# A change to a kernel

A Trainium2 kernel in Tile. Each change is traced through the code before it is run; then its result is given, and at the end why.

## The inputs

From the reference program:

~~~python
D_MODEL = 1024
BATCH = 1
SEQ = 256
DEPTH = 2
N_HEADS = 16
HEAD_DIM = 64
N_KV_HEADS = 4
ROT_DIM = HEAD_DIM // 4
ROPE_THETA = 500000.0
MOBA_BLOCK = 256
MOBA_TOPK = 3
MOBA_QCHUNK = 32
WINDOW = 128
D_FF = 2816
CONV_W = 3
N_A = DEPTH // 2
N_B = DEPTH - N_A
EPS = 1e-6
NEG = -1e30
DEPTH_2 = 1
N_MIXERS = 4
CHUNK = 64
CONV_K = 5
PLE_DIM = 256
GDN_QK_HEADS = 8
GDN_V_HEADS = 16
GDN_HEAD_DIM = 128
GDN_KEY_WIDTH = GDN_QK_HEADS * GDN_HEAD_DIM
GDN_VAL_WIDTH = GDN_V_HEADS * GDN_HEAD_DIM
GDN_CONV_CH = 2 * GDN_KEY_WIDTH + GDN_VAL_WIDTH
GDN_IN = GDN_CONV_CH + GDN_VAL_WIDTH + 4 * GDN_V_HEADS
M2_D_INNER = 2 * D_MODEL
M2_HEAD_DIM = 64
M2_HEADS = M2_D_INNER // M2_HEAD_DIM
M2_GROUPS = 4
M2_HEADS_PER_GROUP = M2_HEADS // M2_GROUPS
M2_STATE = 128
M2_CONV_CH = M2_D_INNER + 2 * M2_GROUPS * M2_STATE
M2_IN = M2_D_INNER + M2_CONV_CH + 2 * M2_HEADS
HG_EXPAND = 128
HG_HEADS = D_MODEL // HG_EXPAND
HG_WIDTH = HG_HEADS * HG_EXPAND
HG_IN = 5 * HG_WIDTH
GLA_HEADS = 4
def setup_inputs(seed=0):
    out = dict(first_inputs(seed))
    for name, value in second_inputs(seed + 1).items():
        if name != "x":
            out[name + "_2"] = value
    return out
def setup_inputs(seed=0):
    import zlib
    import numpy as np
    out = dict(_drawn_inputs(seed))
    spreads = {}
    factors = {'attn_norm': 8.0,
     'kv_norm': 7.343,
     'sinks_b': 33.605,
     'ffn_norm': 3.127,
     'conv_b': 5.176,
     'gdn_norm_w_2': 16.321,
     'moe_b_group_2': 64.0,
     'moe_b_router_2': 21.67}
    for name, (base, spread) in spreads.items():
        noise = np.random.default_rng([zlib.crc32(name.encode()), seed]).standard_normal(out[name].shape)
        drawn = base * np.exp(spread * noise) if base else spread * noise
        out[name] = jnp.asarray(drawn.astype(out[name].dtype))
    for name, factor in factors.items():
        out[name] = (out[name] * factor).astype(out[name].dtype)
    return out
~~~

## The kernel

This version passes the check below. Parts that the changes do not touch are left out, as marked.

~~~python
import math
from contextlib import ExitStack, contextmanager, nullcontext
from itertools import chain
from types import SimpleNamespace
import numpy as np
import concourse.bass as bass
import concourse.tile as tile
from concourse import mybir
from concourse.bass import ds
from concourse._compat import with_exitstack
F32 = mybir.dt.float32
F32R = mybir.dt.float32r
# ... lines 13 to 16 left out
PSUM = bass.MemoryType.PSUM
P = 128
T = 256
D = 1024
KD = D // P
# ... lines 22 to 68 left out
def tile_two_blocks(ctx: ExitStack, tc: tile.TileContext, A, out_ap):
    nc = tc.nc
    cp = ctx.enter_context(tc.tile_pool(name="cp", bufs=1))
    pk = ctx.enter_context(tc.tile_pool(name="pk", bufs=2))
    B = SimpleNamespace(few=2, n=0)
    B.dr = ctx.enter_context(tc.tile_pool(name="dr", bufs=1, space=bass.MemoryType.DRAM))
    by_tile = lambda name, *kinds: dict(reuse_waits="tile") if name in kinds else {}
    @contextmanager
    def weights(name, raw=4, parts=3, width=2048, piece=1024, pool=1 << 30):
        with ExitStack() as st:
            B.width, B.piece, B.pool, B.n = width, piece, pool, 0
            how = by_tile(name, "c", "d")
            raws = lambda: st.enter_context(tc.tile_pool(name="wr" + name, bufs=raw, **how))
            if name != "d":
                B.wr = raws()
            B.ws = st.enter_context(tc.tile_pool(name="ws" + name, bufs=parts, **how))
            if name == "d":
                B.wr = raws()
            yield
    @contextmanager
    def phase(name, acc=3):
        with ExitStack() as st:
            how = by_tile(name, "c", "d1", "d2", "e")
            B.wk = st.enter_context(tc.tile_pool(name="wk" + name, bufs=2, **how))
            if acc:
                B.pa = st.enter_context(tc.tile_pool(name="pa" + name, bufs=acc, space=PSUM, **how))
            B.pb = st.enter_context(tc.tile_pool(name="pb" + name, bufs=1, space=PSUM, **how))
            B.st = dict(tag="st")
            yield
    FIRST = (0, 2), (2, 5), (5, 8)
    fst = ctx.enter_context(ExitStack())
    fp = fst.enter_context(tc.tile_pool(name="fp", bufs=1))
    nv = cp.tile([P, 7, KD], F32, name="nv")
    nc.sync.dma_start(nv, A["norms"])
    x = cp.tile([P, KD, T], F32, name="x")
    for a, b in FIRST:
        nc.sync.dma_start(x[:, a:b], A["x"][:, a:b])
# ... lines 106 to 115 left out
    R = SimpleNamespace(gw=cp.tile([P, KD, 37], F32, name="gw"), row=cp.tile([P, 2, 36], F32, name="row"))
    kept = lambda sh=(4, T), ty=F32: cp.tile([P, *sh], ty, name="kept", tag="kept", bufs=3)
    def load_rest():
        nc.sync.dma_start(pos, A["positions"].to_broadcast([P, T]))
        nc.sync.dma_start(csts[0], A["cst0"])
        nc.sync.dma_start(cw, A["convs"])
        nc.sync.dma_start(sk, A["sinks"].to_broadcast([P, NH]))
        nc.sync.dma_start(ln, A["lns"])
    def late():
        nc.sync.dma_start(cw5, A["gconv"])
        nc.sync.dma_start(nw, A["gnorm"])
# ... lines 127 to 162 left out
    def wload(ap, n):
        for r0 in range(0, n, B.width):
            w = min(B.width, n - r0)
            raw = B.wr.tile([P, B.width], F32, name="raw", tag="raw")
            nc.sync.dma_start(raw[:, :w], ap[:, r0 : r0 + w])
            yield from parts_of(raw, w, r0)
    def parts_of(raw, w, r0=0):
        for a in range(0, w, B.piece):
# ... lines 171 to 173 left out
            B.hi = nc.scalar.activation(hi[:, :m], raw[:, a : a + m], AF.Copy)
# ... lines 175 to 180 left out
    def split(hi, lo, src):
        nc.scalar.activation(hi, src, AF.Copy)
        nc.vector.tensor_tensor(lo, src, hi.bitcast(F32), op=ALU.subtract)
    def mm3(ps, wh, wl, ah, al, first, last):
        nc.tensor.matmul(ps, wh, ah, start=first, stop=False, skip_group_check=True)
        nc.tensor.matmul(ps, wh, al, start=False, stop=False, skip_group_check=True)
        return nc.tensor.matmul(ps, wl, ah, start=False, stop=last, skip_group_check=True)
    @contextmanager
    def behind(*ins):
        with ExitStack() as st:
            for i in ins:
                st.enter_context(tc.issue_after(i.ins))
            yield
    def weave(*parts):
        parts = [[0, *p] for p in parts]
        while parts:
            p = min(parts, key=lambda p: p[0] / p[1])
            p[0] += 1
            if next(p[2], p) is p:
                parts.remove(p)
    def proj(*args, **kw):
        for _ in proj_steps(*args, **kw):
            pass
    def proj_steps(wname, chunk, nk, act, evac, m0=0, ps=None, ks=None, both=None):
# ... lines 205 to 210 left out
        for k0 in range(k1, k2, step):
            n = min(step, k2 - k0)
            plain = max(0, min(full.plain - k0, n)) if full else 0
            raw = B.wr.tile([P, B.width], F32, name="raw", tag="raw")
            nc.sync.dma_start(raw[:, : n * 256], A[wname][chunk][:, k0 * 256 : (k0 + n) * 256])
            if plain:
                rv = raw.rearrange("p (k c) -> p k c", c=256)
                for m in range(2):
                    for k in range(plain):
                        nc.tensor.matmul(ps[:, m], rv[:, k, m * P : (m + 1) * P], full.f[:, k0 + k], start=k0 + k == 0 and m == 0,
                                         stop=k0 + k == nk - 1, skip_group_check=True)
# ... lines 222 to 238 left out
    def proj_plain(wname, chunk, nk, act, evac, m0=0, ps=None, ks=None):
# ... lines 240 to 242 left out
        for k0 in range(k1, k2, 2):
            raw = B.wr.tile([P, 2, 256], F32, name="raw", tag="raw")
            nc.sync.dma_start(raw, A[wname][chunk][:, k0 * 256 : (k0 + 2) * 256].rearrange("p (k c) -> p k c", c=256))
            for m in range(2):
                for k in range(2):
                    nc.tensor.matmul(ps[:, m], raw[:, k, m * P : (m + 1) * P], act(k0 + k), start=k0 + k == 0 and m == 0,
                                     stop=k0 + k == nk - 1, skip_group_check=True)
# ... lines 250 to 254 left out
    def proj_tm(raw, act, evac, parts=None):
        pss = [B.pa.tile([P, T], F32, name="acc", tag="acc") for _ in range(2)]
# ... lines 257 to 272 left out
    class Sums:
# ... lines 274 to 288 left out
        def by_token(self):
            st = B.pb.tile([P, self.n, 2], F32, name="st", **B.st)
            for i in range(self.n):
                for t in range(2):
                    nc.tensor.matmul(st[:, i, t : t + 1], self.acc[:, i, t * P : (t + 1) * P], ones_d[:, 0:1],
                                     start=True, stop=True)
            return st
    def rsqrt(v, key=""):
# ... lines 297 to 303 left out
        for _ in range(3):
# ... lines 305 to 313 left out
    def rstd_cols(sums):
        st = sums.by_token()
        v = pk.tile([P, 2], F32, name="var", tag="var")
        nc.vector.tensor_scalar(v, st[:, 0], EPS, None, op0=ALU.add)
        return rsqrt(v)
    def rstd_rows(y):
        r = B.pb.tile([P, T], F32, name="rstd", **B.st)
# ... lines 321 to 324 left out
    def gained(src, gi):
        act = Act(2, KD)
        for _ in gained_steps(act.h, act.l, src, gi, act.f):
            pass
        return act
    def gained_steps(hi, lo, src, gi, full=None):
        for k in range(KD):
            g = nv[:, gi, k : k + 1]
            if full is not None and k < 2:
                nc.scalar.activation(full[:, k], src[:, k], AF.Copy, scale=g)
                continue
            h, l = (f(k) if callable(f) else f[:, k] for f in (hi, lo))
            nc.scalar.activation(h, src[:, k], AF.Copy, scale=g)
# ... lines 338 to 340 left out
    def tables(y):
        r = rstd_rows(y)
        ct, st = (B.wk.tile([P, 1, T], F32, name=n, bufs=1) for n in ("ropec", "ropes"))
        nc.vector.tensor_tensor(ct[:, 0], cosb, r, op=ALU.mult)
        nc.vector.tensor_tensor(st[:, 0], sinb, r, op=ALU.mult)
        return ct.to_broadcast([P, 2, T]), st.to_broadcast([P, 2, T])
# ... lines 347 to 356 left out
    def rope_to(dst, ps, tab):
        raw = B.wk.tile([P, 2, T], F32, name="qraw", tag="qraw")
        sw = B.wk.tile([P, 2, T], F32, name="qsw", tag="qsw")
        nc.scalar.activation(raw, ps, AF.Copy)
        nc.vector.stream_shuffle(sw, raw, SWAP)
        nc.vector.tensor_tensor(dst, raw, tab[0], op=ALU.mult)
        nc.vector.tensor_tensor(sw, sw, tab[1], op=ALU.mult)
        nc.vector.tensor_tensor(dst, dst, sw, op=ALU.add)
    def softmax_pair(q, k, mask, sinks):
        cut = ((0, 128), (128, 384))
        mm = B.wk.tile([P, 2, 2], F32, name="mm", tag="mm")
        both = B.pb.tile([P, 2, 512], F32, name="sc", tag="sc", bufs=2)
# ... lines 369 to 371 left out
        for s in sc:
            nc.tensor.matmul(edges(s), identr, edges(mask), start=True, stop=False, skip_group_check=True)
        for s, h in zip(sc, hs):
            nc.tensor.matmul(s[:, 0:128], q[h, 0:128], k[h, 0:128], start=False, stop=True, skip_group_check=True)
        for s, h in zip(sc, hs):
            nc.tensor.matmul(s[:, 128:384], q[h, 128:256], k[h, :], start=False, stop=True, skip_group_check=True)
# ... lines 378 to 399 left out
        for h in range(2):
            for i, (a, b) in enumerate(cut):
                if sinks is not None or i:
                    nc.vector.tensor_scalar(pr[:, h, a:b], pr[:, h, a:b], rs[:, h, i : i + 1], None, op0=ALU.mult)
                else:
                    nc.scalar.activation(pr[:, h, a:b], pr[:, h, a:b], AF.Copy, scale=rs[:, h, i : i + 1])
        return pr, both
    def attend_pair(pr, both, v0, v1, act, t):
        pts = B.wk.tile([P, 2, 384], F32, name="pts", tag="pts", bufs=2)
        for h in range(2):
            for b in range(3):
                nc.tensor.transpose(both[:, h, b * P : (b + 1) * P], pr[:, h, b * P : (b + 1) * P], ident)
            if h:
                nc.scalar.activation(pts[:, h], both[:, h, :384], AF.Copy)
# ... lines 414 to 416 left out
        for i, (v, b, first, last) in enumerate(((0, 0, True, True), (0, 1, True, False), (1, 2, False, True))):
            for h, vh in enumerate((v0, v1)):
                nc.tensor.matmul(o[h * HD : (h + 1) * HD, min(i, 1)], vh[v], pts[:, h, b * P : (b + 1) * P], start=first, stop=last,
                                 skip_group_check=True)
        by_tile = lambda x: x.rearrange("p (i c) -> p i c", c=P)
        if t < act.plain:
            nc.scalar.activation(by_tile(act.f[:, t]), o, AF.Copy)
# ... lines 424 to 430 left out
    def ffn(l, sums, hp):
# ... lines 432 to 458 left out
        nc.scalar.activation(r, rstd_rows(y), AF.Copy)
# ... lines 460 to 471 left out
    def gdn_gates(x):
        wab = B.wk.tile([P, KD, 64], F32, name="wab", tag="on", bufs=3)
        nc.scalar.dma_start(wab, A["w_ab"])
        dtb = B.wk.tile([P, 2, NHD], F32, name="dtb", bufs=1)
        nc.scalar.dma_start(dtb, A["gate_b"].to_broadcast([P, 2, NHD]))
        ps = B.pb.tile([P, 2, 64], F32, name="ab", **B.st)
# ... lines 478 to 504 left out
        po = B.pb.tile([P, 2, 3, NV], F32, name="offs", **B.st)
# ... lines 506 to 512 left out
        pg = B.pb.tile([P, T], F32, name="pg", **B.st)
# ... lines 514 to 529 left out
    def conv5(m, ps):
        u = B.wk.tile([P, T], F32, name="u", tag="u", bufs=3)
        wv = cw5[:, m, :]
        nc.scalar.activation(u, ps, AF.Copy, scale=wv[:, 2:3])
# ... lines 534 to 538 left out
    def inputs(G, project, kq, vt):
# ... lines 540 to 543 left out
        def run(steps):
            for i, _ in enumerate(steps):
# ... lines 546 to 548 left out
        def lengths(m, ps, j):
# ... lines 550 to 553 left out
            def sums():
                if not m:
                    ss.append(B.pb.tile([P, 2, 2], F32, name="ss", **B.tr))
# ... lines 557 to 578 left out
        def values(m, ps):
            u = conv5(16 + G.v0 + m, ps)
            silu2(u, u)
            def turn():
                tr = B.pb.tile([P, 2, P], F32, name="tr", **B.tr)
                for t in range(2):
                    nc.tensor.transpose(tr[:, t, :], u[:, t * P : (t + 1) * P], ident)
                nc.vector.tensor_tensor(G.vt[:, :, m], tr, G.kn[:, :, m // 2 : m // 2 + 1].to_broadcast([P, 2, P]), op=ALU.mult)
# ... lines 587 to 598 left out
    Gs = [Group(g) for g in range(4)]
    with phase("ab", 4), tc.tile_pool(name="hp", bufs=1) as hp, weights("ab", 3, 5, 2048, 512):
        B.st = dict(tag="sc", bufs=2)
        warm = B.wk.tile([P, 1], F32, name="warm", bufs=1)
        nc.vector.memset(warm, 0.0)
        nc.scalar.activation(warm, warm, AF.Copy)
        zeros = B.wk.tile([P, T], F32, name="zeros", tag="t")
        nc.vector.memset(zeros, 0.0)
        idle = B.pb.tile([P, 2, 512], F32, name="idle", **B.st)
        for _ in range(9):
            nc.tensor.matmul(idle[:, 0, :T], zeros[:, :P], zeros, start=True, stop=True)
        raw = B.wr.tile([P, 2048], F32, name="raw", tag="raw")
        for a, b in FIRST:
            nc.scalar.dma_start(raw[:, a * 256 : b * 256], A["w_v"][0][:, a * 256 : b * 256])
# ... lines 613 to 615 left out
        for _ in gained_steps(act.h, act.l, x, 0, act.f):
# ... lines 617 to 620 left out
        def fetch(c):
            raws.append(B.wr.tile([P, 2048], F32, name="raw", tag="raw"))
            nc.sync.dma_start(raws[-1], A["w_v"][c])
        fetch(1)
        nc.sync.dma_start(csts[1], A["cst1"])
        fetch(2)
        load_rest()
        for c in range(4):
            if c == 1:
                fetch(3)
            proj_tm(raws[c], act, lambda t, ps: nc.scalar.activation(block(t, c), ps, AF.Copy, scale=y[:, t : t + 1] if c == 3 else 1.0),
# ... lines 632 to 661 left out
        raw = B.wr.tile([P, 2048], F32, name="raw", tag="raw")
        nc.sync.dma_start(raw, A["w_kv"][1])
        proj_tm(raw, act, lambda t, ps: nc.scalar.activation(v1[:, t, :], ps, AF.Copy, scale=y[:, t : t + 1]))
        out = Act(2, KD)
        for c in range(4):
            q1 = B.wk.tile([P, 2, T], F32, name="q1", tag="qk")
            proj("w_q", c, KD, actq, None, both=lambda ps: rope_to(q1, ps, tab))
            for m in range(2):
                t = 2 * c + m
                kvp = t // 4
                heads = [4 * (2 * kvp + s) + t % 4 for s in range(2)]
                pr, both = softmax_pair(q1[:, m, :], k1[:, kvp, :], masks[1], [sk[:, h : h + 1] for h in heads])
                vs = [[v1[:, j, (2 * kvp + s) * HD : (2 * kvp + s + 1) * HD] for j in range(2)] for s in range(2)]
                attend_pair(pr, both, vs[0], vs[1], out, t)
        sums = Sums()
        for c in range(4):
# ... lines 678 to 683 stand in the diff
        nc.scalar.dma_start(R.br, A["b_route"].to_broadcast([P, 36]))
        yield
        gb = wk.tile([P, 2, 36, KD], F32, name="gbt", tag="KQ", bufs=1)
        for i, w in enumerate((R.gw[:, :, :36], gb[:, 1].rearrange("p c k -> p k c"))):
            nc.vector.tensor_tensor(w, wr, ln[:, 0, i, :, None].to_broadcast([P, KD, 36]), op=ALU.mult)
        nc.vector.memset(R.gw[:, :, 36:], 1.0 / D)
        yield
        nc.gpsimd.tensor_copy(gb[:, 0], R.gw[:, :, :36].rearrange("p k c -> p c k"))
        sums = wk.tile([P, 2, 36], F32, name="gbs", bufs=1)
        nc.vector.tensor_reduce(sums, gb, axis=AX.X, op=ALU.add)
        yield
        row = B.pb.tile([P, 2, 36], F32, name="gb", **tag)
        nc.tensor.matmul(row, con("ones"), sums, start=True, stop=True)
        nc.vector.tensor_copy(R.row, row)
        nc.vector.tensor_tensor(R.row[:, 1], R.row[:, 1], R.br, op=ALU.add)
    def route_logits(x, R, rt, ks):
        for t in range(2):
            for k in ks:
                nc.tensor.matmul(rt[:, t], x[:, k, t * P : (t + 1) * P], R.gw[:, k], start=k == 0 and t == 0, stop=k == KD - 1,
                                 skip_group_check=True)
    def token_norm(R, rt, stats):
        st = stats.by_token()
        m = pk.tile([P, 2, 2], F32, name="lnm", tag="lnm")
        mean, nm = m[:, 0], m[:, 1]
        v = pk.tile([P, 2], F32, name="var", tag="var")
        nc.vector.tensor_copy(mean, rt[:, :, 36])
        nc.vector.tensor_tensor(nm, mean, mean, op=ALU.mult)
        nc.vector.scalar_tensor_tensor(v, st[:, 0], LN_EPS, nm, op0=ALU.add, op1=ALU.subtract)
        r = rsqrt(v)
        nc.vector.scalar_tensor_tensor(nm, mean, -1.0, r, op0=ALU.mult, op1=ALU.mult)
        lg = cp.tile([P, 2, 36], F32, name="lg", tag="off")
        for t in range(2):
            nc.vector.scalar_tensor_tensor(lg[:, t], R.row[:, 0], nm[:, t : t + 1], R.row[:, 1], op0=ALU.mult, op1=ALU.add)
            nc.vector.scalar_tensor_tensor(lg[:, t], rt[:, t, :36], r[:, t : t + 1], lg[:, t], op0=ALU.mult, op1=ALU.add)
        return lg, r, nm
# ... lines 719 to 725 stand in the diff
            B.st = dict(tag="Y", bufs=2)
            wk = B.wk
            B.tr = dict(tag="tr")
            e.nw = nw
            e.W = gp.tile([P, 2, 2, 4, P], F32, name="W", tag="W")
            e.V = gp.tile([P, 2, 4, 64], F32, name="V")
            e.z16 = gp.tile([P, 16, 32], F32, name="z16")
            for t in (e.W, e.V, e.z16):
                nc.gpsimd.memset(t, 0.0)
            e.pick = gp.tile([P, P], F32R, name="pick")
            nc.gpsimd.tensor_copy(e.pick, ident)
            first = [gp.tile([P, 4, T], F32, name="first", tag="vt", bufs=4) for _ in range(2)]
            act = lambda k: first[k // 4][:, k % 4]
            for k in range(KD):
                nc.scalar.activation(act(k), x[:, k], AF.Copy, scale=nv[:, 5, k : k + 1])
            y = rstd_cols(sums)
            r = wk.tile([P, T], F32, name="r", bufs=1)
            nc.scalar.activation(r, rstd_rows(y), AF.Copy)
# ... lines 744 to 749 left out
            made = inputs(Gs[0], early, kept(), kept((2, 4, P)))
# ... lines 751 to 760 left out
            def solve(G):
                def put(h, o):
                    s = slice(h, h + 2)
                    nc.vector.scalar_tensor_tensor(G.z[:, s], o, e.nw, G.z[:, s], op0=ALU.mult, op1=ALU.mult)
                yield from gdn_invert(G, e)
                yield from gdn_solve(G, e, put)
# ... lines 767 to 771 left out
            def gates(*gs):
                for G in gs:
                    G.z = kept() if G.g < 3 else gp.tile([P, 4, T], F32, name="z", tag="vt", bufs=4)
                    yield from sigma(G, project)
            for g in range(4):
                work = [((18, 18, 19, 17)[g], decays(Gs[g]))]
                if g:
                    work.append(((0, 26, 23, 31)[g], solve(Gs[g - 1])))
                if g < 3:
                    work.append(((24, 16, 16)[g], later(Gs[g + 1]) if g else chain(made, later(Gs[1]))))
                if g in (1, 2):
                    work.append((11, gates(Gs[g - 1])))
                if g == 3:
                    work.append((16, gates(*Gs[2:])))
                weave(*work)
# ... lines 787 to 791 left out
            def finish():
                for c in range(4):
                    yield from wout(c, 12, 16)
                    route_logits(x, R, rt[0], seen[:-2])
                    del seen[:-2]
                route_logits(x, R, rt[0], seen)
            for G in Gs[:3]:
                small = G.g < 2
                G.oh = gp.tile([P, 4, T], F32R, name="oh", tag="kq", bufs=2) if small else kept(ty=F32R)
                G.ol = gp.tile([P, 4, T], F32R, name="ol", tag="vt", bufs=4) if small else kept(ty=F32R)
                split(G.oh, G.ol, G.z)
            act = [lambda k: Gs[k // 4].oh[:, k % 4], lambda k: Gs[k // 4].ol[:, k % 4]]
            acc = [B.pa.tile([P, 2, T], F32, name="acc", tag="acc") for _ in range(3)]
            acc.append(B.pb.tile([P, 2, T], F32, name="acc4", tag="gr", bufs=2))
            def wout(c, k1, k2):
# ... lines 807 to 813 stand in the diff
            R.lg, R.r, R.nm = token_norm(R, rt[0], stats)
    def gdn_decays(G, e):
        wk = B.wk
        for n in range(2):
            kk = G.kq[:, n, :]
            KQ = wk.tile([P, 2, 2, 3, P], F32, name="KQ", tag="KQ", bufs=1)
            for j, src in enumerate((kk, G.kq[:, 2 + n, :])):
                gr = B.pb.tile([P, 4, P], F32, name="gr", tag="gr", bufs=2)
                for t in range(2):
                    nc.tensor.matmul(gr[:, 2 * t : 2 * t + 2], kk[:, t * P : (t + 1) * P], src, start=True, stop=True)
                sign = 1.0 if j else -1.0
                for to, blk in ((KQ[:, 1, j, 0:2], gr[:, 0:2]), (KQ[:, 0, j, 1:3], gr[:, 2:4]),
                                (KQ.rearrange("p d j b c -> p (d j b) c")[:, 3 * j : 3 * j + 9 : 8], gr[:, 0::3])):
                    nc.scalar.activation(to, blk, AF.Copy, scale=sign)
            for d in range(2):
                for j in range(2):
                    v = KQ[:, 1 - d, j, 0::2]
                    nc.gpsimd.affine_select(out=v, in_=v, pattern=[[0, 2], [-1 if d else 1, P]], compare_op=ALU.is_gt,
                                            fill=0.0, base=1, channel_multiplier=1 if d else -1)
# ... lines 833 to 835 left out
            for hl in range(2):
                v = 2 * n + hl
                bc = B.pb.tile([P, 2, T], F32, name="bc", tag="gr", bufs=2)
# ... lines 839 to 856 left out
    def gdn_blocks(G, e):
        wk = B.wk
# ... lines 859 to 864 left out
        for c in range(4):
            s = band(c)
            for n in range(2):
                blk = lambda d: G.PA[n][s, :, d, 0, :].rearrange("p h (b c) -> p b h c", c=128)[:, 0::2, :, s]
                nc.vector.transpose(pt[s, :, 1, 2 * n : 2 * n + 2, :], blk(1))
                nc.scalar.activation(pt[s, :, 0, 2 * n : 2 * n + 2, :], blk(0), AF.Copy)
# ... lines 871 to 890 left out
    def gdn_invert(G, e):
        wk = B.wk
        pr = G.pr.rearrange("p t d h c -> p (t d h) c")
        new = lambda name: B.pb.tile([P, 512], F32, name=name, tag="Y", bufs=2)
# ... lines 895 to 898 left out
        pq = pl.rearrange("p t d h c -> p (t d h) c")
        zp = new("zp")[:, :256].rearrange("p (q c) -> p q c", c=16)
        for q in range(16):
            for c in range(4):
                s = band(c)
                nc.tensor.matmul(zp[s, q], G.pt[s, q], pq[s, q, 0:16], start=True, stop=True, tile_position=(32 * c, 32 * c))
            if q % 2 == 2 - 1:
                yield
        nc.scalar.activation(e.z16[:, :, 0:16], zp, AF.Copy)
# ... lines 908 to 917 left out
        for c in range(4):
            s = band(c)
            nc.scalar.activation(W[s, :, 0, :, s], G.pr[s, :, 0], AF.Copy)
# ... lines 921 to 939 left out
        nc.scalar.activation(zs, zp, AF.Copy)
# ... lines 941 to 952 left out
        for i, (d, a, b) in enumerate(pairs):
            dst, src = W[band(a), :, d, :, band(b)], wp[band(a)]
            nc.scalar.activation(dst, src, AF.Copy) if i % 2 else nc.vector.tensor_copy(dst, src)
        yield
        half = (slice(0, 64), slice(64, 128))
        eight = lambda x: x.rearrange("p (t h c) -> p t h c", t=2, h=4)
        zq = eight(new("zq"))
        for t, h in th:
            for a in range(2):
                b = 1 - a
                nc.tensor.matmul(zq[half[b], t, h, :], pa(h)[half[a], a, 0, t * 256 + 64 * b : t * 256 + 64 * b + 64],
                                 e.V[half[a], t, h, :], start=True, stop=True)
# ... lines 965 to 967 left out
        nc.scalar.activation(zt, zq, AF.Copy)
        wq = eight(new("wq"))
        for t, h in th:
            for a in range(2):
                b = 1 - a
                nc.tensor.matmul(wq[half[a], t, h, :], zt[half[b], t, h, :], W[half[b], t, a, h, half[b]], start=True, stop=True)
            if (t * 4 + h) % 8 == 8 - 1:
                yield
        nc.scalar.activation(W[half[0], :, 0, :, half[1]], wq[half[0]], AF.Copy)
        nc.vector.tensor_copy(W[half[1], :, 1, :, half[0]], wq[half[1]])
        yield
    def gdn_solve(G, e, put):
        wk = B.wk
        hds = [(i % 2, 1 - i // 2) for i in range(4)]
        new = lambda name: wk.tile([P, 2, 2, P], F32, name=name, tag="U", bufs=4)
        bank = lambda name: B.pb.tile([P, 2, 2, P], F32, name=name, tag="Y", bufs=2)
# ... lines 984 to 986 left out
        for step in range(2):
            if step:
                for n in ns:
                    R = bank("R")
                    for h, d in hds:
                        nc.tensor.matmul(R[:, 1 - d, h], G.PA[n][:, h, d, 0, 128:256], U[n][0][:, d, h],
                                         start=True, stop=True)
                    src[n] = new("rv")
                    nc.vector.tensor_tensor(src[n], R, vv[n], op=ALU.add)
                    yield
            for n in ns:
                Y = bank("Y")
                for h, d in hds:
                    t = step ^ d
                    nc.tensor.matmul(Y[:, t, h], e.W[:, t, d, 2 * n + h, :], src[n][:, t, h], start=True, stop=True)
                u = new("u")
                nc.scalar.activation(u, Y, AF.Copy)
                U[n].append(u)
                yield
        st = pk.tile([P, 2, 2, 2], F32, name="ost", tag="ost")
        os = []
        for n in ns:
# ... lines 1009 to 1016 left out
            for t in range(2):
                for h in range(2):
                    nc.scalar.activation(sq, o[:, t, h], AF.Square, accum_out=st[:, n, t, h : h + 1])
# ... lines 1020 to 1022 left out
        nc.vector.scalar_tensor_tensor(v, st, 1.0 / P, G.qs, op0=ALU.mult, op1=ALU.mult)
# ... lines 1024 to 1037 left out
    NG, NE, NHID = 4, 8, 256
# ... lines 1039 to 1049 left out
    def tokens(x, M, R):
        for c in range(4):
            tr = B.pb.tile([P, 2, 256], F32, name="xtr", tag="ga", bufs=GA)
            for j in range(2):
                k = 2 * c + j
                for t in range(2):
                    M.tr = nc.tensor.transpose(tr[:, t, j * P : (j + 1) * P], x[:, k, t * P : (t + 1) * P], ident)
            M.xc = nc.scalar.activation(M.xt[:, :, c * 256 : (c + 1) * 256], tr, AF.Copy)
        for t in range(2):
            M.xx = nc.scalar.activation(M.xth[:, t], M.xt[:, t], AF.Identity, scale=R.r[:, t : t + 1], bias=R.nm[:, t : t + 1])
        for t in range(2):
            nc.scalar.activation(M.xt[:, t], M.xt[:, t], AF.Identity, scale=R.r[:, t : t + 1], bias=R.nm[:, t : t + 1])
# ... lines 1062 to 1065 left out
    def route(lg, M):
        sm = lambda name, *sh: B.wk.tile([P, 2, *sh], F32, name=name, bufs=1)
        oh = sm("g1h", NG)
        gl = lg[:, :, 0:NG]
        gm = first_max(gl, NG, oh)
        pp = B.pb.tile([P, 3, NG], F32, name="pp", tag="rt", bufs=1)
        nc.tensor.matmul(pp[:, 0, :], con("below"), oh[:, 0, :], start=True, stop=True)
        nc.tensor.matmul(pp[:, 1, :], con("ones"), oh[:, 0, :], start=True, stop=False)
        nc.tensor.matmul(pp[:, 1, :], con("below"), oh[:, 1, :], start=False, stop=True)
        nc.tensor.matmul(pp[:, 2, :], con("ones"), oh[:, 0, :], start=True, stop=False)
        M.mm = nc.tensor.matmul(pp[:, 2, :], con("ones"), oh[:, 1, :], start=False, stop=True)
        key = sm("key", NG)
        nc.vector.scalar_tensor_tensor(key, pp[:, 0:2, :], 1.0, oh, op0=ALU.add, op1=ALU.mult)
# ... lines 1079 to 1081 left out
        def over():
            nc.vector.tensor_reduce(M.place[:, :, 0], key, axis=AX.X, op=ALU.add)
            nc.vector.tensor_scalar(M.place, M.place, -1.0 - P, None, op0=ALU.add)
            ov = B.wk.tile([P, NG], F32, name="ov", bufs=1)
            nc.vector.tensor_scalar(ov, pp[:, 2, :], float(P), None, op0=ALU.is_gt)
            of = B.wk.tile([P, 2], F32, name="of", bufs=1)
            nc.vector.tensor_reduce(of[:, 0:1], ov, axis=AX.X, op=ALU.max)
            nc.vector.tensor_tensor(ov, ov, con("iota")[:, 0:NG], op=ALU.mult)
            nc.vector.tensor_reduce(of[:, 1:2], ov, axis=AX.X, op=ALU.max)
            nc.vector.tensor_copy(M.over, of)
        def weigh():
            ge = sm("ge", NG)
            nc.vector.tensor_tensor(ge, gl, gm.to_broadcast([P, 2, NG]), op=ALU.subtract)
# ... lines 1095 to 1098 left out
            es4 = sm("es4", NG, NE)
            nc.vector.tensor_tensor(es4, lg[:, :, NG:].rearrange("p t (g e) -> p t g e", e=NE),
                                    oh[:, :, :, None].to_broadcast([P, 2, NG, NE]), op=ALU.mult)
# ... lines 1102 to 1118 left out
    def by_slot(put, M, xgh, xgl, ahead=2, whole=None, **tag):
        ns = put.shape[2]
        def gather(ps, f, i, src, first, last):
            for t in range(2):
                M.ga = nc.tensor.matmul(ps[:, f % 2], src[:, t, f * P : (f + 1) * P], put[:, t, :], start=first and t == 0, stop=last and t == 1,
                                        skip_group_check=True)
        for f in range(0, KD, 2):
            if f % ahead == 0:
                pss = [B.pb.tile([P, 2, ns], F32, name="ga", **tag) for _ in range(ahead // 2)]
                for j in range(f, f + ahead):
                    gather(pss[(j - f) // 2], j, 0, M.xth, j % 2 == 0, False)
            ps = pss[f % ahead // 2]
            for j in range(2):
                gather(ps, f + j, 1, M.xtl, False, j == 1)
            for j in range(f, f + 2):
                g, b = (ln[:, 0, i, j : j + 1] for i in range(2))
                if whole is not None:
                    M.slot = nc.scalar.activation(whole[:, j], ps[:, j - f], AF.Identity, scale=g, bias=b)
                    continue
                M.slot = nc.scalar.activation(xgh[:, j, :], ps[:, j - f], AF.Identity, scale=g, bias=b)
                full = B.wk.tile([P, ns], F32, name="full", tag="full")
                nc.vector.tensor_scalar(full, ps[:, j - f], g, b, op0=ALU.mult, op1=ALU.add)
                nc.vector.tensor_tensor(xgl[:, j, :], full, xgh[:, j, :].bitcast(F32), op=ALU.subtract)
            yield
        if whole is not None:
            for j in range(KD):
                split(xgh[:, j, :], xgl[:, j, :], whole[:, j])
            yield
    def of_slot(put, M, get, cb, **tag):
        ns = put.shape[2]
        cp_ = B.pb.tile([P, ns // P, NE], F32, name="cbp", **tag)
        for s in range(ns // P):
            for t in range(2):
                nc.tensor.matmul(cp_[:, s, :], put[:, t, s * P : (s + 1) * P].bitcast(F32), M.wi[:, t, :],
                                 start=t == 0, stop=t == 1)
        nc.vector.tensor_copy(cb, cp_)
        yield
        for s in range(0, ns, P):
            tr = B.pb.tile([P, T], F32, name="ptr", **tag)
            for t in range(2):
                nc.tensor.transpose(tr[:, t * P : (t + 1) * P], put[:, t, s : s + P].bitcast(F32), ident)
            nc.scalar.activation(get[:, s // P, :], tr, AF.Copy)
            yield
    def experts(n, wgu, wd, xgs, cbs, done, aside=(), first=(), whole=None):
        sums = lambda: [B.pb.tile([P, 512], F32, name=f"y{c}", tag=f"y{c}", bufs=B.few) for c in range(2)]
        y = {0: sums()}
        queue = list(aside)
# ... lines 1166 to 1171 left out
        def enter(g, e, gu, half):
            if whole and not g and not e:
                for k in range(4):
                    nc.tensor.matmul(gu, whole[0][:, half * 4 + k, :P], whole[1][half][:, k, :], start=not half and not k,
                                     stop=half == 1 and k == 3)
                return
            xgh, xgl = xgs(g)
            if whole and not g and e == 1 and not half:
                ws = [(i * 1024, 1024, hi.rearrange("p k c -> p (k c)"), lo.rearrange("p k c -> p (k c)"))
                      for i, (hi, lo, _) in enumerate(whole[2])]
            else:
                ws = wload(wgu(g, e, half), 2048)
            for a, n1, hi, lo in ws:
                hv = hi.rearrange("p (k c) -> p k c", c=512)
                lv = lo.rearrange("p (k c) -> p k c", c=512)
                for k in range(n1 // 512):
                    kg = half * 4 + a // 512 + k
# ... lines 1189 to 1196 left out
        def turn(g, e, sg):
            tr = B.pb.tile([P, 2, P], F32, name="htr", tag="ht")
            for j in range(2):
                nc.tensor.transpose(tr[:, j, :], sg[:, j * P : (j + 1) * P], ident)
            hh = B.wk.tile([P, 2, P], F32R, name="mh", tag="mh")
            hl = B.wk.tile([P, 2, P], F32R, name="ml", tag="ml")
            split(hh, hl, tr)
# ... lines 1204 to 1219 left out
        for g in range(n):
            for e in range(NE):
                gu = B.pb.tile([P, 512], F32, name="gu", tag="gu", bufs=2)
# ... lines 1223 to 1236 left out
    def scatter(x, M, y, get, a, then=None, **tag):
        yh, yl = (B.wk.tile([P, D], F32R, name=i, tag=i, bufs=1) for i in ("yh", "yl"))
        for f in range(0, KD, 2):
            if f % 4 == 0:
                s = slice(f * P, (f + 4) * P)
                M.yh = nc.scalar.activation(yh[:, s], y[f // 4], AF.Copy)
                nc.vector.tensor_tensor(yl[:, s], y[f // 4], yh[:, s].bitcast(F32), op=ALU.subtract)
                yield
            ps = B.pb.tile([P, 2, T], F32, name="yo", **tag)
            for j in range(2):
                s = slice((f + j) * P, (f + j + 1) * P)
                nc.tensor.matmul(ps[:, j], yh[:, s], get, start=True, stop=False)
                nc.tensor.matmul(ps[:, j], yl[:, s], get, start=False, stop=True)
# ... lines 1250 to 1267 stand in the diff
            with behind(M.slot):
                tr = B.pb.tile([P, 2, T], F32, name="xn", **tag)
                for j in range(2):
                    for t in range(2):
                        nc.tensor.transpose(tr[:, j, t * P : (t + 1) * P], M.xt[:, t, (k + j) * P : (k + j + 1) * P], ident)
                for j in range(k, k + 2):
                    nc.scalar.activation(x[:, j], tr[:, j - k], AF.Identity, scale=ln[:, 0, 0, j : j + 1], bias=ln[:, 0, 1, j : j + 1])
            yield
    def ready(x, M, k):
        for j in (k, k + 1):
            M.last = nc.scalar.activation(M.xg[:, j, :T], x[:, j], AF.Copy, scale=ln[:, 1, 0, j : j + 1])
        if not k:
            s = M.sums = B.wr.tile([P, 4, 2, T], F32, name="sums", tag="raw")
# ... lines 1281 to 1288 left out
    GA = 4
    def first_weights(M):
        raws = [B.wr.tile([P, 4, 512], F32, name="raw", tag="raw") for _ in range(3)]
        for i, raw in enumerate(raws):
            nc.sync.dma_start(raw.rearrange("p k c -> p (k c)"), A["w_gu"][i // 2, i % 2])
        parts = []
        for i in range(2):
            hi = B.ws.tile([P, 2, 512], F32R, name="whi", tag="whi")
            lo = B.ws.tile([P, 2, 512], F32R, name="wlo", tag="wlo")
            with behind(M.xx):
                parts.append((hi, lo, nc.scalar.activation(hi, raws[2][:, 2 * i : 2 * i + 2], AF.Copy)))
        def low():
            for i, (hi, lo, _) in enumerate(parts):
                nc.vector.tensor_tensor(lo, raws[2][:, 2 * i : 2 * i + 2], hi.bitcast(F32), op=ALU.subtract)
        return raws, parts, low
    def moe(x):
        with tc.tile_pool(name="mp", bufs=1, reuse_waits="tile") as mp:
            M = SimpleNamespace()
            M.wi = mp.tile([P, 2, NE], F32, name="wi")
            M.place = mp.tile([P, 2, 1], F32, name="place")
            M.over = mp.tile([P, 2], I32, name="over")
# ... lines 1310 to 1318 stand in the diff
            puts = M.put.rearrange("p t g s -> p t (g s)")
            half = lambda i: (puts[:, :, i * 256 : (i + 1) * 256], M, *(v[:, :, i * 256 : (i + 1) * 256] for v in (xgh, xgl)))
# ... lines 1321 to 1328 stand in the diff
                        next(fill)
                    with behind(M.fill, M.xx):
                        put, over, weigh = route(R.lg, M)
                        put(0), put(1)
                    with behind(M.mm):
                        next(fill)
                    tokens_low(M)
                    with behind(M.fill):
                        whole = B.wr.tile([P, KD, 256], F32, name="whole", tag="raw")
                        gather = by_slot(*half(0), 8, whole, tag="ga", bufs=GA)
                        raws, parts, low = first_weights(M)
                        with behind(parts[-1][2]):
                            for _ in range(KD // 2):
                                next(gather)
                    with behind(M.ga, M.low, parts[-1][2]):
                        over()
                        weigh()
                        put(2), put(3)
                        low()
                        next(gather)
                with phase("d2", 0):
                    M.any = nc.values_load(M.over[0:1, 0:1], min_val=0, max_val=1)
                    def xgs(g):
                        s = slice(g * P, (g + 1) * P)
                        return xgh[:, :, s], xgl[:, :, s]
                    def then(k):
                        if not k:
                            M.xg = mp.tile([P, KD, T + 2], F32, name="xg", tag="xgl")
                            nc.scalar.activation(M.xg[:, :, T:], ln[:, 1].rearrange("p i k -> p k i"), AF.Copy)
# ... lines 1358 to 1365 stand in the diff
                moe_overflow(x, M)
    def moe_overflow(x, M):
        with tc.If(M.any > 0):
            with phase("ov", 0):
                B.few = 1
                grp = nc.sync.value_load(M.over[0:1, 1:2], min_val=0, max_val=NG - 1)
                pg = B.wr.tile([P, 2, T], F32R, name="pg5", tag="raw")
                put, get = pg[:, 0].rearrange("p (t s) -> p t s", t=2), pg[:, 1:]
                for t in range(2):
                    nc.vector.tensor_scalar(put[:, t, :], con("iota"), M.place[:, t], None, op0=ALU.is_equal)
                cb = B.wk.tile([P, 1, NE], F32, name="cb5", bufs=1)
                xg = B.wr.tile([P, 2, KD, P], F32R, name="xg5", tag="raw")
                xgh, xgl = xg[:, 0], xg[:, 1]
                for _ in chain(by_slot(put, M, xgh, xgl, tag="ga", bufs=2), of_slot(put, M, get, cb, tag="yo")):
                    pass
                wgu = A["w_gu"].rearrange("(g e) h p c -> g e h p c", e=NE)
                wd = A["w_ed"].rearrange("(g e) p c -> g e p c", e=NE)
                experts(1, lambda g, e, h: wgu[ds(grp, 1), e, h].rearrange("o p c -> (o p) c"),
                        lambda g, e: wd[ds(grp, 1), e].rearrange("o p c -> (o p) c"), lambda g: (xgh, xgl),
                        lambda g: cb[:, 0], lambda g, y: scatter(x, M, y, get[:, 0, :], 1.0, lambda k: ready(x, M, k), tag="yo"))
# ... lines 1386 to 1388 left out
    def gate_weights():
        raws = []
        for c in range(4):
            raws.append(B.wr.tile([P, KD, 256], F32, name="gate", tag="raw"))
            nc.sync.dma_start(raws[-1], A["pe_gate"][c].rearrange("p (k c) -> p k c", c=256))
        return raws
    def embed(x, M):
        with phase("e", 7):
            wk = B.wk
            halves = M.out()
            xo = lambda j, n=1: halves[j // 4][:, j % 4 : j % 4 + n]
            r = wk.tile([P, 2, T], F32, name="r", bufs=1)
            def norm():
                st = B.pb.tile([P, 2, 2], F32, name="st", **B.st)
                for i in range(2):
                    for t in range(2):
                        M.mm = nc.tensor.matmul(st[:, i, t : t + 1], M.sums[:, 1 - i, 0, t * P : (t + 1) * P], ones_d[:, 0:1],
                                                start=True, stop=True)
                m = pk.tile([P, 2, 2], F32, name="lnm", tag="lnm")
                nc.vector.tensor_copy(m, st)
# ... lines 1409 to 1415 left out
                rp = B.pb.tile([P, 2, T], F32, name="lnr", **B.st)
                spread(rp[:, 0], y)
                M.mm = spread(rp[:, 1], m[:, 1])
                M.xo = nc.scalar.activation(r, rp, AF.Copy)
                for k in range(0, KD, 2):
                    rr, nm = (r[:, i : i + 1].to_broadcast([P, 2, T]) for i in range(2))
                    with behind(M.xo):
                        nc.vector.tensor_tensor(xo(k, 2), x[:, k : k + 2], rr, op=ALU.mult)
                        M.xo = nc.vector.tensor_tensor(xo(k, 2), xo(k, 2), nm, op=ALU.add)
                    for j in range(k, k + 2):
                        nc.scalar.activation(xo(j), xo(j), AF.Identity, scale=ln[:, 1, 0, j : j + 1], bias=ln[:, 1, 1, j : j + 1])
                yield
            def evac(m, ps):
# ... lines 1429 to 1437 left out
                nc.vector.tensor_tensor(s, s, M.pp[m // 4][:, m % 4], op=ALU.mult)
                nc.vector.tensor_tensor(s, s, xo(m)[:, 0], op=ALU.add)
# ... lines 1440 to 1442 left out
            def products(c, cols, ks):
                for k in ks:
                    for i in cols:
                        act = M.xg[:, k] if c < 2 else xo(k)[:, 0]
# ... lines 1447 to 1458 left out
            with behind(M.xo):
# ... lines 1460 to 1476 left out
def _layout(i):
# ... lines 1478 to 1512 left out
    a["pe_proj"] = np.moveaxis(_cols(i["pe_w_proj_2"][0]), 1, 0).reshape(P, -1)
    a["lns"] = _vec(np.stack([i["ln_g_2"][0], i["ln_b_2"][0]], 1))
    return {k: np.ascontiguousarray(v) for k, v in a.items()}
def kernel(**inputs):
# ... lines 1517 to 1520 left out
    A = {n: nc.dram_tensor(n, a.shape, mybir.dt.from_np(a.dtype), kind="ExternalInput").ap() for n, a in arrays.items()}
    out = nc.dram_tensor("out", (P, KD, T), F32, kind="ExternalOutput").ap()
    with tile.TileContext(nc) as tc:
        tile_two_blocks(tc, A, out)
# ... lines 1525 to 1527 left out
~~~

## The check

Each version is built for the chip and then run in the instruction-level simulator with its race detector on. The run must end, and the outputs must be finite and agree with the reference within bounds. A version can fail by a data race, a semaphore race, a deadlock, NaN or inf, wrong values, a read of memory that it has not written, or a refusal by the build. The simulator fills memory that was never written with NaN and refuses most reads of bytes that still belong to an earlier tile. Tile gives a tile its slot at its first write; tiles of one tag take their slots in the order in which the code first writes them, while other ready work may be reordered; a deadlock over slots is found when the kernel is built. The race detector takes semaphore waits and drains, with what follows from them, as order. Queue order serves between TensorE's matmuls and transposes, except in the row-tile case below; on another engine it does not order a compute instruction's write after an earlier compute instruction's read, whatever the distance. It also counts as data races, when nothing orders them, two engines on one PSUM bank and 32-partition quadrant, reads included; two matmuls from different row tiles of one tiling mode into one bank and quadrant; and two Pool instructions in which different Q7 cores both read or both write the same 16 partitions, the cores being counted from each operand's start partition. A wait on an engine's compute instruction covers its earlier compute instructions. Most reads of SBUF or PSUM bytes last written under another tensor's name are refused, padding included.

## Change 1, to the kernel above

~~~diff
--- before.py
+++ after.py
@@ -678,6 +678,7 @@
             proj("w_o_b", c, KD, out, add_to(x, sums), m0=2 * c)
         sums = ffn(1, sums, hp)
     fst.close()
+    lp = ctx.enter_context(tc.tile_pool(name="lp", bufs=1))
     def early_route(R, wk, tag):
         wr = wk.tile([P, KD, 36], F32, name="wrt", bufs=1)
         nc.scalar.dma_start(wr, A["w_route"])
@@ -719,7 +720,7 @@
     def gdn(x, sums):
         with ExitStack() as st:
             B.width, B.piece, B.pool, B.n = 512, 512, 1 << 30, 0
-            B.wr = st.enter_context(tc.tile_pool(name="wrc", bufs=11, reuse_waits="tile"))
+            B.wr = st.enter_context(tc.tile_pool(name="wrc", bufs=9, reuse_waits="tile"))
             B.ws = st.enter_context(tc.tile_pool(name="wsc", bufs=5, reuse_waits="tile"))
             gp = st.enter_context(tc.tile_pool(name="gd", bufs=1, reuse_waits="tile"))
             st.enter_context(phase("c", 3))
@@ -807,7 +808,21 @@
                 how, x = (proj_plain, lambda k: Gs[3].z[:, k - 12]) if k1 else (proj_steps, act)
                 return how("w_gout", c, NV, x, evac, m0=2 * c, ps=acc[c], ks=(k1, k2))
             R.br = wk.tile([P, 36], F32, name="brt", bufs=1)
-            weave((40, early_route(R, wk, B.tr)), (46, solve(Gs[3])), (24, chain(*(wout(c, 0, 12) for c in range(4)))))
+            R.pp = lp.tile([P, 4, T], F32, name="pp_late")
+            def late_side():
+                for c in range(2):
+                    p = B.wr.tile([P, 2, T], F32, name="p", tag="raw")
+                    nc.sync.dma_start(p, A["p"])
+                    raw = B.wr.tile([P, 2, 2, P], F32, name="raw", tag="raw")
+                    nc.sync.dma_start(raw, A["pe_proj"].rearrange("p (c k m f) -> p c k m f", c=4, k=2, m=2)[:, 2 + c])
+                    yield
+                    ps = B.pb.tile([P, 2, T], F32, name="ppp", tag="Y", bufs=2)
+                    for m in range(2):
+                        for k in range(2):
+                            nc.tensor.matmul(ps[:, m], raw[:, k, m], p[:, k], start=not m and not k, stop=k == 1, skip_group_check=True)
+                    nc.scalar.activation(R.pp[:, 2 * c : 2 * c + 2], ps, AF.Copy)
+                    yield
+            weave((12, late_side()), (40, early_route(R, wk, B.tr)), (46, solve(Gs[3])), (24, chain(*(wout(c, 0, 12) for c in range(4)))))
             rt.append(B.pb.tile([P, 2, 37], F32, name="rt", **B.tr))
             for _ in finish():
                 pass
@@ -1250,18 +1265,18 @@
             nc.vector.scalar_tensor_tensor(x[:, f : f + 2], x[:, f : f + 2], a, ps, op0=ALU.mult, op1=ALU.add)
             then and then(f)
             yield
-    def side(M, tag):
+    def side(M, **tag):
         p = B.wk.tile([P, 2, T], F32, name="p", bufs=1)
         nc.sync.dma_start(p, A["p"])
-        raw = B.wr.tile([P, 4, 2, 2, P], F32, name="raw", tag="raw")
-        nc.sync.dma_start(raw.rearrange("p c k m f -> p (c k m f)"), A["pe_proj"])
+        raw = B.wr.tile([P, 2, 2, 2, P], F32, name="raw", tag="raw")
+        nc.sync.dma_start(raw.rearrange("p c k m f -> p (c k m f)"), A["pe_proj"][:, :1024])
         yield
-        for c in range(4):
+        for c in range(2):
             ps = B.pb.tile([P, 2, T], F32, name="ppp", **tag)
             for m in range(2):
                 for k in range(2):
                     M.fill = nc.tensor.matmul(ps[:, m], raw[:, c, k, m], p[:, k], start=not m and not k, stop=k == 1, skip_group_check=True)
-            nc.scalar.activation(M.pp[c // 2][:, 2 * (c % 2) : 2 * (c % 2) + 2], ps, AF.Copy)
+            nc.scalar.activation(M.pp[0][:, 2 * c : 2 * c + 2], ps, AF.Copy)
             yield
     def layer_norm(x, M, **tag):
         for k in range(0, KD, 2):
@@ -1310,9 +1325,9 @@
             M.put = kept((2, NG, P), F32R)
             M.xth = mp.tile([P, 2, D], F32R, name="xth")
             M.xtl = mp.tile([P, 2, D], F32R, name="xtl")
-            M.pp = [kept() for _ in range(2)]
-            get = mp.tile([P, NG, T], F32R, name="get", tag="get")
-            M.out = lambda: (kept(), mp.tile([P, 4, T], F32, name="xo", tag="get"))
+            get = kept(ty=F32R)
+            M.pp = [kept(), R.pp]
+            M.out = lambda: (kept(), kept())
             cb = mp.tile([P, NG, NE], F32, name="cb")
             xgh = mp.tile([P, KD, NG * P], F32R, name="xgh", tag="xgh")
             xgl = mp.tile([P, KD, NG * P], F32R, name="xgl", tag="xgl")
@@ -1321,8 +1336,7 @@
             with weights("d", 8, 5, 2048, 1024):
                 M.xt = B.wr.tile([P, 2, D], F32, name="xt", tag="raw")
                 with phase("d1", 0):
-                    pq = dict(tag="pq", bufs=3)
-                    fill = side(M, pq)
+                    fill = side(M, tag="pq", bufs=2)
                     next(fill)
                     tokens(x, M, R)
                     with behind(M.tr):
@@ -1358,8 +1372,7 @@
                             M.gate = gate_weights()
                         ready(x, M, k)
                     last = dict(tag="yo"), dict(tag="gu", bufs=2, then=then)
-                    pq.update(tag="yo", bufs=1)
-                    aside = [of_slot(puts, M, get, cb, tag="yo"), fill, layer_norm(x, M, tag="yo"), by_slot(*half(1), tag="yo")]
+                    aside = [of_slot(puts, M, get, cb, tag="yo"), layer_norm(x, M, tag="yo"), by_slot(*half(1), tag="yo")]
                     experts(NG, lambda g, e, h: A["w_gu"][g * NE + e, h], lambda g, e: A["w_ed"][g * NE + e], xgs,
                             lambda g: cb[:, g], lambda g, y: scatter(x, M, y, get[:, g, :], 1.0 if g else ALPHA, **last[g == NG - 1]), aside, (M.xx, M.low), (whole, raws, parts))
                 embed(x, M)
~~~

### Trace

1. The hunks, in diff order.
 - New pool `lp` (bufs=1, SBUF), opened after `fst.close()`.
 - `wrc` goes from 11 slots to 9.
 - `R.pp` is one [P,4,T] F32 tile. `late_side()` takes four tiles of tag "raw" and two PSUM tiles of tag "Y", writes `R.pp`, and joins the `weave`.
 - `side` loads 1024 columns of `pe_proj`, does two chunks and writes only `M.pp[0]`.
 - `get` moves from `mp` to `kept`, `M.pp[1]` becomes `R.pp`, and the second output half moves to `kept`.
 - "pq" goes from 3 bufs to 2, with no retargeting to "yo".
 - `fill` leaves `aside`.

2. Space. One `wrc` slot is 512 F32, 2 KiB per partition: `B.width` is 512, the `proj_plain` tile is [P,2,256], and the new p [P,2,T] and raw [P,2,2,P] are also 512 elements. Two slots give back 4096 bytes and `R.pp` takes 4·256·4 = 4096. In the MoE part, `mp` loses the "get" tag (4·256·4 = 4096) while `lp` stays open with 4096. Both sums are unchanged. `lp` enters `ctx` after `fst` has closed, so the pools close last in, first out.

3. PSUM in phase c. `pa` has 3 banks. The printed `pb` tags are Y (2), gr (2) and tr (1), 8 in all. `ppp` is 2·256·4 = 2 KiB, one bank, and reuses Y, so no bank is added. In d1 the printed tags are ga 4, rt 1 and pq now 2, one fewer than before.

4. Indices of `late_side`. `pe_proj` has 256·1024/128 = 2048 columns per partition, viewed as c=4,k=2,m=2,f=128. c=0 takes chunk 2 and writes `R.pp[:, 0:2]`; c=1 takes chunk 3 and writes `R.pp[:, 2:4]`. The removed code put chunks 2 and 3 in `M.pp[1][:, 0:2]` and `[:, 2:4]`. The reader is `M.pp[m // 4][:, m % 4]`, so m=4..7 reads `R.pp[:, 0..3]`, all four written. `side` reads `[:, :1024]`, chunks 0 and 1, into a raw of 2·2·2·128 = 1024 elements, and writes `M.pp[0][:, 0:2]` and `[:, 2:4]`. No column is left unwritten.

5. Accumulation. Only m=0,k=0 has `start`, which the Trainium skill says clears the bits of the whole bank on the quadrants written. m=0,k=1 adds; m=1,k=0 finds clear bits and overwrites; m=1,k=1 adds. The outputs span all 128 partitions, so every quadrant was cleared. The operands are F32 in SBUF and the output is in PSUM; ScalarE reads PSUM and writes F32 to SBUF, which is legal.

6. Can the new Y tile deadlock with `solve(Gs[3])`? Suppose solve yields inside `zp` with a Y slot held, and `ppp` is next in tag order. It takes the other slot or waits for one. If it gets a slot, its release needs p, raw, four matmuls and one ScalarE copy, none of which reads a solve tile. If both slots are held, the later `zp` matmuls and the evacuation `nc.scalar.activation(e.z16[:, :, 0:16], zp, AF.Copy)` need no new Y slot, so one comes free.
 The printed pairs in `gdn_solve` likewise end in an SBUF copy before more tiles are needed: `nc.scalar.activation(u, Y, AF.Copy)` for Y and the `tensor_tensor` into `src[n]` for R. Some solve lines are left out and cannot be checked tile by tile.

7. Can p and raw starve in `wrc`? At most they wait for slots held by earlier tiles of the tag, for c=1 raws of `wout(c, 0, 12)` among them. Those raws are consumed into `acc`, whose four tiles are taken ahead of the weave, from `oh`/`ol` of groups 0 to 2. `Gs[3].z` enters only with k1=12, in `finish`, after the weave. So the raw chain does not depend on the Y chain: the edge from Y to raw has no edge back. `late_side` holds two slots for each c, four at most, and 9 leaves at least five. Each printed projection step takes one raw at a time; the early loader is partly left out.

8. Another Tensor writer is now woven in. Solve's tiled matmuls with `tile_position=(32 * c, 32 * c)` target their own Y tile, and `ppp` has another bank. Two live tiles never share one, so neither the row-tile rule nor a ScalarE read of `ppp` meets a shared bank.

9. Generator trips of `side`. There are three yields: after the DMAs, after c=0 and after c=1. The printed calls are the one after `fill =`, one inside `behind(M.tr)` and one inside `behind(M.mm)`: three. No `StopIteration` arises, and both chunks are issued before d1 closes. `M.fill` is set by the second call, ahead of `with behind(M.fill, M.xx)`. The two "pq" tiles have one slot each.

10. The "kept" tag, 3 slots. First writes in code order: pp0 (fill c=0), put (`put(0)`), get (`of_slot` in d2), then the two output halves in embed. Does a half need a slot whose tile waits on that half? pp0 lives until evac, which also reads `xo(m)`. If slots went round in rotation, the first half would take pp0's slot and lock. The old order was pp0, put, pp1, first half, and rotation would have locked there too; that version builds, so free slots are picked.
 put ends with `of_slot` and `by_slot(*half(1))`; get ends with the last `scatter`. Both precede embed, and `moe_overflow` makes its own put and get. So two slots come free for two halves. The last gdn tiles in the tag, `oh` and `ol` of group 2, end with `wout`, before the MoE needs three slots.

11. Types of `get`: `kept(ty=F32R)` is [P,4,T], NG is 4, `get[:, s // P, :]` receives [P,256], and it is multiplied with F32R `yh`. Every get row is written for s=0,128,256,384. put is 2·4·128 = 1024 elements, the same slot size.

12. Removing `fill` from `aside`. Among the waits that go are those on its "yo" tiles; nothing else read them. The lines that walk `queue` are left out; the remaining generators keep their order, and `layer_norm` still stands before `by_slot(*half(1))`. `M.slot` is set by the d1 gathers, before `behind(M.slot)` uses it.

13. Names. `R.pp` is set on the outer `R` in `gdn`, as `R.lg` is, and read in `moe`, after `gdn` sets `R.lg`. The local `R` in `gdn_solve` is another scope. ScalarE writes all of `R.pp` before embed's VectorE read, and Tile tracks that dependency.

14. Weighing. No fault was found. The riskiest new access is the second output half taking a "kept" slot while pp0 is alive; the last `scatter` read of `get` before `embed(x, M)` closes it. Next is `ppp` in Y, closed by its copy to `R.pp`. The forecast is a pass, with leftover doubt in the unseen queue and loader lines.

Verdict before the run: it passes the check (chance of passing: 85 in 100).

### Result

The version passed the check. It also gave the right result on a Trainium2 chip.

## Why change 1 passed

A near version was refused by the build:

~~~text
ValueError: Not enough space for pool "wkd2" with 16 kb per partition, max_allocated=0 in MemoryType.SB. There was 14.25 kb per partition left
  Pool allocated at kernel.py:92
  line 1537, in kernel: tile_two_blocks(tc, A, out)
~~~

From that version to this one:

~~~diff
--- before.py
+++ after.py
@@ -1326,7 +1326,7 @@
             M.xth = mp.tile([P, 2, D], F32R, name="xth")
             M.xtl = mp.tile([P, 2, D], F32R, name="xtl")
+            get = kept(ty=F32R)
             M.pp = [kept(), R.pp]
-            get = mp.tile([P, NG, T], F32R, name="get", tag="get")
-            M.out = lambda: (kept(), mp.tile([P, 4, T], F32, name="xo", tag="get"))
+            M.out = lambda: (kept(), kept())
             cb = mp.tile([P, NG, NE], F32, name="cb")
             xgh = mp.tile([P, KD, NG * P], F32R, name="xgh", tag="xgh")
~~~

The near version ran out of SBUF in phase `d2`. The change adds a long-lived tile, `R.pp = lp.tile([P, 4, T], F32, ...)`: 4·256·4 = 4096 bytes per partition, in a pool still open through the MoE. In the `gdn` part two of the 2 KiB `wrc` slots pay for it (11 to 9). Those slots belong to `gdn` alone, so `moe` must find room of its own, at least the 1.75 KiB by which the message shows the near version short.

`get = kept(ty=F32R)` and `M.out = lambda: (kept(), kept())` find 4096 bytes. The "get" tag leaves `mp`, and `kept` was already allocated with `bufs=3` in `cp`, where dropping one of two `M.pp` tiles left room.

The near version kept both "get" tiles in `mp`. The build needed 16 KiB for "wkd2" and had 14.25 KiB, 1.75 KiB short. Removing the 4 KiB tag implies 18.25 KiB, 2.25 KiB spare; the passing build prints no figure.

The rule comes from the message: each pool must fit in what the open pools leave.

Three slots then serve five tiles ahead of the overflow arm. `put` and `get` have their last printed readers in the side work and the last `scatter`, before `embed(x, M)` writes the two halves; `M.pp[0]` keeps the third slot.

The trace in hindsight. The forecast was right. Step 2 decided it: 4096 bytes added and 4096 removed, in both parts; the near version lacked the removal in the MoE part. Step 10 closed the price, slots of "kept".

Step 7 is false: "whose four tiles are taken ahead of the weave". Only the `tile()` calls stand there; a slot is taken at the first write, which comes when `wout(c, 0, 12)` runs inside the weave. Its "has no edge back" is also false: the `p` and `raw` slots of `late_side` are freed only by the matmuls into `ppp`, which need a Y slot, so a later raw tile can wait on the Y chain. Step 7's verdict of no deadlock is still borne out by the build.

Steps 6, 7 and 12 leaned on left-out lines of solve, the early loader and the `queue` walk, and step 10 inferred the slot choice from the older version. The pass settles that these give no deadlock or fault in the simulator, and the chip run gave the right result.

To carry over. When a tile is made earlier and kept in a longer-lived pool, add up the bytes for every later phase in which that pool is open, not only the phase where it is written. If the space is recovered by sharing a tag, check that the last readers of enough of the earlier tiles come before the later tiles need slots.
